# A change to a kernel

A Trainium2 kernel in raw Bass for eight cores. Each change is traced through the code before it is run; then its result is given, and at the end why.

## The inputs

From the reference program:

~~~python
D_MODEL = 1024
BATCH = 4
SEQ = 4096
DEPTH = 2
DEC_BATCH = 32
DEC_SEQ = 32
PAST_LEN = 4096
CHUNK = 64
N_MIXERS = 2
N_ATTN_LAYERS = (DEPTH + 1) // 2
N_GMLP_LAYERS = DEPTH // 2
HEAD_DIM = 64
N_HEADS = D_MODEL // HEAD_DIM
N_KV_HEADS = 4
GQA_GROUP = N_HEADS // N_KV_HEADS
WINDOW = 128
WIN_CHUNKS = WINDOW // CHUNK
QKV_DIM = (N_HEADS + 2 * N_KV_HEADS) * HEAD_DIM
GMLP_CHUNK = 128
GMLP_HALF = 3 * D_MODEL
GMLP_GROUPS = 8
GMLP_GROUP_DIM = GMLP_HALF // GMLP_GROUPS
D_FF = 4 * D_MODEL
PLE_DIM = 256
EPS = 1e-6
NEG_INF = -1e30
kernel_name = 'hybrid_swa_sink_gmlp_stream_step'
def setup_inputs(seed: int = 0) -> dict:
    key = jax.random.key(seed)
    ks = jax.random.split(key, 24)
    f32 = jnp.float32
    nrm = lambda k, shape, scale: jax.random.normal(k, shape, f32) * scale
    win_rows = min(WINDOW, PAST_LEN)
    return {
        'x_prompt': nrm(ks[0], (BATCH, SEQ, D_MODEL), 1.0),
        'x_sample': nrm(ks[1], (DEC_BATCH, DEC_SEQ, D_MODEL), 1.0),
        'p_prompt': nrm(ks[2], (DEPTH, BATCH, SEQ, PLE_DIM), 1.0),
        'p_sample': nrm(ks[3], (DEPTH, DEC_BATCH, DEC_SEQ, PLE_DIM), 1.0),
        'cache_k': nrm(ks[4], (N_ATTN_LAYERS, DEC_BATCH, win_rows, N_KV_HEADS, HEAD_DIM), 1.0),
        'cache_v': nrm(ks[5], (N_ATTN_LAYERS, DEC_BATCH, win_rows, N_KV_HEADS, HEAD_DIM), 1.0),
        'g_mix': 1.0 + nrm(ks[6], (DEPTH, D_MODEL), 0.05),
        'g_ffn': 1.0 + nrm(ks[7], (DEPTH, D_MODEL), 0.05),
        'g_ple': 1.0 + nrm(ks[8], (DEPTH, D_MODEL), 0.05),
        'attn_w_qkv': nrm(ks[9], (N_ATTN_LAYERS, D_MODEL, QKV_DIM), D_MODEL ** -0.5),
        'attn_q_norm': 1.0 + nrm(ks[10], (N_ATTN_LAYERS, HEAD_DIM), 0.05),
        'attn_k_norm': 1.0 + nrm(ks[11], (N_ATTN_LAYERS, HEAD_DIM), 0.05),
        'attn_sinks': nrm(ks[12], (N_ATTN_LAYERS, N_HEADS), 1.0),
        'attn_w_o': nrm(ks[13], (N_ATTN_LAYERS, N_HEADS * HEAD_DIM, D_MODEL), (N_HEADS * HEAD_DIM) ** -0.5),
        'gmlp_w_uv': nrm(ks[14], (N_GMLP_LAYERS, D_MODEL, 2 * GMLP_HALF), D_MODEL ** -0.5),
        'gmlp_v_norm': 1.0 + nrm(ks[15], (N_GMLP_LAYERS, GMLP_HALF), 0.05),
        'gmlp_w_s': nrm(ks[16], (N_GMLP_LAYERS, GMLP_GROUPS, GMLP_CHUNK, GMLP_CHUNK), 0.5 * GMLP_CHUNK ** -0.5),
        'gmlp_b_s': 1.0 + nrm(ks[17], (N_GMLP_LAYERS, GMLP_GROUPS, GMLP_CHUNK), 0.02),
        'gmlp_w_out': nrm(ks[18], (N_GMLP_LAYERS, GMLP_HALF, D_MODEL), GMLP_HALF ** -0.5),
        'ffn_w1': nrm(ks[19], (DEPTH, D_MODEL, D_FF), D_MODEL ** -0.5),
        'ffn_w2': nrm(ks[20], (DEPTH, D_FF, D_MODEL), D_FF ** -0.5),
        'ple_w_proj': nrm(ks[21], (DEPTH, PLE_DIM, D_MODEL), PLE_DIM ** -0.5),
        'ple_w_gate': nrm(ks[22], (DEPTH, D_MODEL, D_MODEL), D_MODEL ** -0.5),
    }
~~~

## The kernel

This version passes the check below. Parts that the changes do not touch are left out, as marked.

~~~python
from contextlib import ExitStack
import numpy as np
import concourse.bass as bass
import concourse.mybir as mybir
from concourse.bass_utils import run_bass_kernel_spmd
F32 = mybir.dt.float32
BF16 = mybir.dt.bfloat16
AF = mybir.ActivationFunctionType
ALU = mybir.AluOpType
AX = mybir.AxisListType
EPS = 1e-6
N_HEADS = 16
SLOPES = [2.0 ** (-8.0 * (h + 1) / N_HEADS) for h in range(N_HEADS)]
NEG = -32768.0
NST = 2
TPS = 8
TP = TPS * 128
TMAX = TP + 128
NTOK = NST * TP + 128
NWB = 6
SLOT = 4096
AW = 73728 // 2
CN_G = 0
CN_QK = 48
CN_QS = 50
CN_SINK = 58
CN_VG = 74
CN_N = 98
GCOL = {"n0": 0, "nh": 0, "gn": 8, "fn0": 16, "fn1": 24, "pn0": 32, "pn1": 40}
def groups_of(st):
    return [(0, 512), (512, 512)] + ([(TP, 128)] if st == NST - 1 else [])
def tiles_of(t0, n):
    return range(t0 // 128, (t0 + n) // 128)
def by_chunk(ph, gi):
    return ph in ("gn", "n0", "nh")
def pooled(ph, gi):
    return ph == "nh" or ph == "n0" and gi != 0
def norm_tail(st, ph, gi, lag=0):
    out = [[] for _ in range(lag)] + [([] if by_chunk(ph, gi) else [("nm", st, ph, gi)]) + [("rs", st, ph, gi)]]
    if not ph.startswith("fn"):
        out += [[("ap", st, ph, gi, c), ("ap", st, ph, gi, c + 1)] for c in range(0, 8, 2)]
    return out
def unslot(slots):
    return [s for slot in slots for s in slot]
def pairwise(x, y):
    n = max(len(x), len(y))
    return [(x[i] if i < len(x) else []) + (y[i] if i < len(y) else []) for i in range(n)]
def merged(*parts):
    live = [[list(p), float(t), 0.0] for p, t in parts]
    out = []
    while live:
        s = min(live, key=lambda x: x[2] / x[1])
        if not s[0]:
            live.remove(s)
            continue
        steps, cost = s[0].pop(0)
        s[2] += cost
        out += steps
    return out
def flat(bundles):
    return [s for steps, _ in bundles for s in steps]
def small(gi):
    return gi in ("h", 2)
def head_job(kind, st, gi, c):
    return (kind, st, gi, c // 4 * 4 if small(gi) else c)
def qkv_bundles(st, gi, n, halo=False):
    out, wait = [], []
    if small(gi):
        jobs = [("kp", st, gi, 0)] + ([] if halo else [("qp", st, gi, 0), ("qp", st, gi, 4)])
        for j in jobs:
            out.append(([j + (0,)] + wait, 2048))
            out.append(([j + (1,)], 2048))
            wait = [("hb",) + j]
            if j[0] == "kp":
                out.append(([("vp", st, gi, 0 if halo else TPS)] + wait, 2048))
                wait = []
        return out + [([], 1024), (wait, 0)]
    lag = 2 if gi == 0 else 1
    for c in [("kp", st, gi, p) for p in range(2)]:
        out.append(([c + (0,), c + (1,)], 8 * n))
        wait.append(("hb",) + c)
    for t in tiles_of(*groups_of(st)[gi]):
        out.append(([("vp", st, gi, t)] + wait[:1], 8 * 256))
        wait = wait[1:]
    for q in [("qp", st, gi, c) for c in range(8)]:
        due = len(wait) - lag + 1
        out.append(([q + (0,)] + wait[:max(due, 0)] + [q + (1,)], 8 * n))
        wait = wait[max(due, 0):] + [("hb",) + q]
    out += [([w], 512) for w in wait]
    return out
def pooled_norm(st, ph, gi):
    out = [[("psq", st, ph, gi, c)] for c in range(2)]
    out += [[("nm", st, ph, gi, c)] + ([("psq", st, ph, gi, c + 2)] if c < 6 else []) for c in range(8)]
    return out + norm_tail(st, ph, gi)
def doubled(slots):
    return [slots[i] + (slots[i + 1] if i + 1 < len(slots) else []) for i in range(0, len(slots), 2)]
def threaded(bundles, slots, first):
    out = []
    for i, (steps, cost) in enumerate(bundles):
        j = i - first
        out.append((steps + (slots[j] if 0 <= j < len(slots) else []), cost))
    return out + [(x, 512) for x in slots[max(0, len(bundles) - first):]]
def attn_bundles(st, tiles):
    units = [(t, g) for t in tiles for g in range(4)]
    out = []
    for i in range(len(units) + 3):
        if i < len(units):
            for half in range(2):
                out.append(([("sc", st) + units[i] + (half,)], 1024))
        if 2 <= i < len(units) + 2:
            out.append(([("pv", st) + units[i - 2]], 1024))
        if i >= 3 and units[i - 3][1] == 3:
            out.append(([("tr", st, units[i - 3][0])], 1024))
    return out
def sample_bundles(st):
    out = []
    for g in range(4):
        out += [([("ss", st, g, kt)], 1024) for kt in range(2)]
        if g:
            out.append(([("spv", st, g - 1)], 1300))
    out += [([], 1024), ([("spv", st, 3)], 1300), ([], 1024), ([("tr", st, TPS)], 1024)]
    return out
def wo_bundles(st, gi, n, wait=()):
    out = []
    for dc in range(8):
        out.append(([("wo", st, gi, dc, 0)], 4 * max(n, 128)))
        steps = [("wo", st, gi, dc, 1), ("cp", st, "fn0", gi, dc), ("sq", st, "fn0", gi, dc)]
        if dc == 1:
            steps += wait
        out.append((steps, 4 * max(n, 128)))
    return out, unslot(norm_tail(st, "fn0", gi))
def blocks8(kind, st, tag, ph, ng):
    seq = [(dc, gi) for dc in range(6) for gi in range(ng)] + [(dc, gi) for gi in range(ng) for dc in (6, 7)]
    out, wait = [], []
    for dc, gi in seq:
        out.append((kind, st) + tag + (dc, gi))
        out += wait
        if kind == "wx":
            out.append(("cp", st, ph, gi, dc))
        out.append(("sq", st, ph, gi, dc))
        wait = unslot(norm_tail(st, ph, gi)) if dc == 7 and gi == 0 else []
    return out, [norm_tail(st, ph, gi, gi if ng == 3 else 1) for gi in range(1, ng)]
def ffn_steps(st, l, wait):
    ng = len(groups_of(st))
    out = []
    for f in range(32):
        for gi in range(ng):
            out.append(("w1", st, l, f, gi))
            out += wait.pop(0) if wait else []
    more, tails = blocks8("w2", st, (l,), "pn%d" % l, ng)
    return out + more, tails
def ple_bundles(st, l, gi, n, wait):
# ... lines 153 to 163 left out
    if l == 1:
        return out, []
    tail = norm_tail(st, "gn", gi)
    return out, [[("sq", st, "gn", gi, 7)], [("nm", st, "gn", gi, 6)], [("nm", st, "gn", gi, 7)] + tail[0]] + tail[1:]
def gate_bundles(st, l, tails):
    grp = groups_of(st)
    out, wait = [], tails[0]
    late = []
    if len(tails) > 1:
        wait, late = pairwise(wait, tails[1][:3]), tails[1][3:]
    for gi in range(len(grp)):
        bundles, wait = ple_bundles(st, l, gi, grp[gi][1], pairwise(wait, late) if gi == 1 else wait)
        out += [list(steps) for steps, _ in bundles]
    return out, wait
def rv_tiles(s):
    return [TPS] if s[2] == 2 else list(range(TPS))
def gmlp_steps(st, wait):
    grp = groups_of(st)
    ng = len(grp)
    out = []
    for gi in range(ng):
        for j in range(2):
            for t in tiles_of(*grp[gi]):
                out.append(("vv", st, gi, j, t))
                out += wait.pop(0) if wait else []
    order = [2, 0, 1] if ng == 3 else [0, 1]
    for j in range(2, 8):
        for gi in order:
            out += [("vv", st, gi, j, t) for t in tiles_of(*grp[gi])]
            if j == 7 and gi == 2:
                out.append(("rv", st, gi))
    queue = []
    for g in range(8):
        for j in range(3):
            for gi in range(ng):
                out.append(("uu", st, g, j, gi))
                if (g, j, gi) == (0, 0, 1):
                    out.append(("rv", st, 0))
                queue.append(("sp", st, g, j, gi))
                if len(queue) > 6:
                    out.append(queue.pop(0))
    out += queue
    more, tails = blocks8("wx", st, (), "fn1", ng)
    return out + more, unslot_pairs(tails)
def unslot_pairs(tails):
    wait = []
    for t in tails:
        wait = pairwise(wait, t)
    return wait
def stage_order(st):
    last = st == NST - 1
    grp = groups_of(st)
    ng = len(grp)
    out = [("begin", st)]
    if st == 0:
        out.append(("clear", 0))
        for c in range(8):
            out += [("sq", 0, "n0", 0, c), ("nm", 0, "n0", 0, c)]
        out += unslot(norm_tail(0, "n0", 0))
        out += flat(threaded(qkv_bundles(0, 0, 512), doubled(pooled_norm(0, "nh", "h")), 9))
        out += flat(qkv_bundles(0, "h", 128, halo=True))
        rest = [(slot, 1600) for slot in pooled_norm(0, "n0", 1)]
    else:
        qkv = threaded(qkv_bundles(st, 0, 512), doubled(pooled_norm(st, "n0", 2)), 0)
        out += flat(threaded(qkv, pooled_norm(st, "n0", 1), 4))
        rest = []
    rest += qkv_bundles(st, 1, 512)
    out += merged((attn_bundles(st, range(0, 4)), 58000), (rest, 74000 if st else 92000))
    wo, wait = wo_bundles(st, 0, 512)
    if last:
        wo = qkv_bundles(st, 2, 128) + wo
    out += merged((attn_bundles(st, range(4, 8)), 58000), (wo, 45000 if last else 33000))
    wo, wait = wo_bundles(st, 1, 512, wait)
    if not last:
        out.append(("halo", st))
        out += flat(wo)
    else:
        out += merged((sample_bundles(st), 18000), (wo, 33000))
        wo, wait = wo_bundles(st, 2, 128, wait)
        out += flat(wo)
    steps, tails = ffn_steps(st, 0, [[], wait])
    out += steps
    gates, wait = gate_bundles(st, 0, tails)
    out += unslot(gates)
    steps, wait = gmlp_steps(st, wait)
    out += steps
    steps, tails = ffn_steps(st, 1, wait)
    out += steps
    gates, _ = gate_bundles(st, 1, tails)
    if not last:
        gates[1].append(("clear", 1))
        for c in range(8):
            gates[3 + c].append(("sq", 1, "n0", 0, c))
            gates[5 + c].append(("nm", 1, "n0", 0, c))
        for i, slot in enumerate(norm_tail(1, "n0", 0)):
            gates[(12, 13, 14, 14, 15)[i]] += slot
    return out + unslot(gates)
ORDER = [s for st in range(NST) for s in stage_order(st)]
class Count:
    def __init__(self):
        self.n = 0
        self.at = {}
    def mark(self, key):
        self.n += 1
        self.at[key] = self.n
    def __getitem__(self, key):
        return self.at[key]
WBLOCKS = []
for _st in range(NST):
    WBLOCKS += [("wkv", _st), ("wq0", _st), ("wq1", _st), ("wo0", _st), ("wo1", _st)]
    for _l in range(2):
        if _l == 1:
            WBLOCKS += [("v%d" % j, _st) for j in range(8)]
            WBLOCKS += [("u%d" % j, _st) for j in range(8)]
            WBLOCKS += [("x%d" % j, _st) for j in range(8)]
        WBLOCKS += [("a%d%d" % (_l, j), _st) for j in range(8)]
        WBLOCKS += [("b%d%d" % (_l, j), _st) for j in range(8)]
        WBLOCKS += [("p%d" % _l, _st), ("g%d0" % _l, _st), ("g%d1" % _l, _st)]
WIDX = {b: i for i, b in enumerate(WBLOCKS)}
def weights_of(s):
    k, st = s[0], s[1]
    if k in ("kp", "vp"):
        return ["wkv"]
    if k == "qp":
        return ["wq%d" % (s[3] // 4)]
    if k == "wo":
        return ["wo%d" % (s[3] // 4)]
    if k == "w1":
        return ["a%d%d" % (s[2], s[3] // 4)]
    if k == "w2":
        return ["b%d%d" % (s[2], s[3])]
    if k == "pg":
        return ["p%d" % s[2], "g%d%d" % (s[2], s[4] // 4)]
    if k == "vv":
        return ["v%d" % s[3]]
    if k == "uu":
# ... lines 300 to 303 left out
BANK = {}
FULL = {}
STAT = Count()
SQ = Count()
RING = {}
RINGREL = {}
PSQ = Count()
PRING = {}
SU = Count()
ACCREL = {}
RS = Count()
AP = Count()
NA = Count()
RH = Count()
AD = Count()
ADREL = {}
HID = Count()
H = Count()
PU = {}
PUREL = {}
PR = Count()
US = Count()
SSQ = Count()
RVD = Count()
RVA = Count()
GN = Count()
VG = Count()
WLAST = {}
def tabulate():
    used = [0] * 8
    filled = [0] * 8
    ring = {}
    def take(key, banks, name=None):
        name = name or tuple(banks)
        i = ring.get(name, 0)
        ring[name] = i + 1
        b = banks[i % len(banks)]
        used[b] += 1
        BANK[key] = (b, used[b])
        if key[0] not in ("rs", "hb"):
            filled[b] += 1
            FULL[key] = filled[b]
    pool = None
    pu = 0
    holder = {}
    user = {}
    nring = 0
    for s in ORDER:
        k, st = s[0], s[1]
        if k == "begin":
            pool = [0, 1, 2]
        elif k == "sq":
            SQ.mark(s)
            region = (2 if s[3] == "h" else s[3], s[2].startswith("pn"))
            if by_chunk(*s[2:4]):
                nring += 1
                RING[s] = nring
                RINGREL[nring] = ("nm",) + s[1:]
            elif s[4] == 0:
                ACCREL[s] = user.get(region)
            else:
                SU.mark(s)
                nring += 1
                RING[s] = nring
                RINGREL[nring] = s if s[4] < 7 else ("nm",) + s[1:4]
            if s[4] == 7 and region[1] and not by_chunk(*s[2:4]):
                user[region] = s
        elif k == "psq":
            PSQ.mark(s)
            PRING[PSQ.n] = ("nm",) + s[1:]
        elif k == "cp":
            NA.mark(s)
        elif k == "nm":
            bank = 5 if s[2] == "nh" else 3 if s[2] == "fn0" else 3 + s[3]
            if s[:4] == ("nm", 0, "n0", 1):
                bank = 2
            if len(s) == 4 or s[4] == 0:
                take(("rs",) + s[1:4], [bank])
            STAT.mark(s)
        elif k == "rs":
            RS.mark(s)
        elif k == "ap":
            AP.mark(s)
            user[2 if s[3] == "h" else s[3], False] = s
        elif k in ("kp", "qp"):
            if s[4] == 0:
                take(s[:4], [0, 1, 2, 6, 7] if s[2] == 0 else [0, 1] if s[2] == 2 else pool)
            else:
                hb = ("hb",) + s[:4]
                SQ.mark(hb)
                nring += 1
                RING[hb] = nring
                RINGREL[nring] = hb
        elif k == "hb":
            take(s, [3])
            STAT.mark(s)
            RH.mark(s)
            AD.mark(s)
            ADREL[AD.n] = ("job", s[1:])
        elif k == "vp":
            take(s, [0, 1, 2, 6, 7] if s[2] == 0 else [0, 1] if s[2] == 2 else pool)
        elif k == "sc":
            take(s, [4, 5] if s[2] < 4 else [4, 5, 2])
            PU[s] = (pu // 2 % 4, pu % 2)
            PUREL[s] = holder.get(PU[s])
            holder[PU[s]] = ("pv",) + s[1:4]
            pu += 1
        elif k in ("pv", "spv"):
            take(s, [6, 7])
        elif k == "tr":
            take(s, [6, 7])
        elif k == "ss":
            take(s, [4, 5, 2])
            if s[3]:
                PU[s] = (s[2], 0)
                PUREL[s] = holder.get(PU[s])
            else:
                PUREL[s] = ("spv", st, s[2] - 2) if s[2] >= 2 else None
        elif k == "wo":
            if s[4] == 0:
                take(s[:4], [0, 1])
        elif k == "w1":
            pool = [0, 1, 2, 6, 7]
            take(s, pool)
            AD.mark(s)
            HID.mark(s)
            ADREL[AD.n] = ("hid", s)
        elif k == "w2":
            take(s, pool)
            H.mark(s)
            user[s[4], False] = s
        elif k == "pg":
            take(s + ("p",), pool)
            take(s + ("g",), pool)
            AD.mark(s)
            H.mark(s)
            ADREL[AD.n] = ("h", s)
        elif k == "vv":
            take(s, pool)
            SSQ.mark(s)
        elif k == "rv":
# ... lines 445 to 452 left out
        elif k == "uu":
            take(s, pool)
            US.mark(s)
        elif k == "sp":
            take(s, pool)
            PR.mark(s)
        elif k == "wx":
            take(s, pool)
        job = {"pg": s + ("g",)}.get(k, s[:4] if k in ("kp", "qp", "wo") else s)
        for name in weights_of(s):
            WLAST[name, st] = job
tabulate()
UKEY = {n: s[1:] for s, n in US.at.items()}
def build_program():
    nc = bass.Bass("TRN2", target_bir_lowering=False)
    def din(name, shape):
        return nc.dram_tensor(name, list(shape), F32, kind="ExternalInput").ap()
    def dout(name, shape):
        return nc.dram_tensor(name, list(shape), F32, kind="ExternalOutput").ap()
    xT = din("xT", [128, 8, NTOK])
    xhT = din("xhT", [128, 8, 128])
    pTd = din("pTd", [2, 128, 2, NTOK])
    ckz = din("ckz", [128, 4, 4, 128])
# ... lines 476 to 502 left out
    def sem(name):
        return es.enter_context(nc.semaphore(name))
    def sb(name, shape, dt):
        return es.enter_context(nc.sbuf_tensor(name, list(shape), dt))
# ... lines 507 to 514 left out
    bias4 = sb("bias4", [128, 6, 128], BF16)
# ... lines 516 to 532 left out
    pb = [es.enter_context(nc.psum_tensor(f"pb{i}", [128, 512], F32)) for i in range(8)]
    def carve(lo, shape, dt):
# ... lines 535 to 538 left out
        else:
            ap = arena[:, lo // 2:lo // 2 + n]
            assert lo + 2 * n <= 2 * AW
        if len(shape) == 2:
            ap = ap.rearrange("p (a b) -> p a b", a=shape[0])
        elif len(shape) == 3:
            ap = ap.rearrange("p (a b c) -> p a b c", a=shape[0], b=shape[1])
        return ap
# ... lines 547 to 552 left out
    hTh = carve(46720, [8, 128], F32)
# ... lines 554 to 562 left out
    SLB = 9 * 384 * 2
# ... lines 564 to 596 left out
    kvi = sem("kv_cleared")
    wl = [sem(f"w_loaded{i}") for i in range(NWB)]
    xl = [[sem(f"x_loaded{gi}_{c}") for c in range(8)] for gi in range(3)]
    ys = [[sem(f"y_stored{gi}_{c}") for c in range(8)] for gi in range(2)]
    ys2 = sem("y_stored2")
    xpl = [sem(f"xp_loaded{c}") for c in range(8)]
    cnl = sem("cn_loaded")
    hhl = sem("halo_x_loaded")
    bl = sem("bias_loaded")
    pl = sem("p_loaded")
    wsl = sem("spatial_loaded")
# ... lines 608 to 611 left out
    N_INI = 9
    def span_all(st):
        return TP + (128 if st == NST - 1 else 0)
    P_LOADS = {(0, 0): 16, (0, 1): 32, (1, 0): 48, (1, 1): 64}
    def xcount(st, gi):
        return 16 * (st + 1) if gi < 2 else 16
    def wslot(name, st):
        i = WIDX[name, st]
        return i % NWB, 16 * (i // NWB + 1)
    def wview(name, st, a, b):
        return wring[WIDX[name, st] % NWB][:, 0:a * b].rearrange("p (c f) -> p c f", c=a)
    def hview(s, c):
        _, st, ph, gi = s[:4]
        t0, n = (0, 128) if gi == "h" else groups_of(st)[gi]
        if ph == "nh":
            return hTh[:, c, :]
        if ph == "n0" and st == 1 and gi == 0:
            return xp[:, c, :]
        return hT[:, c, t0:t0 + n]
    def rsview(ph, gi, t0, n):
        return rs_t[:, TP:TP + 128] if ph == "nh" else rs_t[:, t0:t0 + n]
    def accview(st, ph, gi):
        if ph.startswith("pn"):
            return adr[gi][:] if gi < 2 else acc2
        t0, n = (TP, 128) if gi == "h" else groups_of(st)[gi]
        return rs_t[:, t0:t0 + n]
    def span(st, gi):
        return (0, 128) if gi == "h" else groups_of(st)[gi]
    def kjob(st, t, g):
        if t < 0:
            return head_job("kp", 0, "h", g // 2)
        return head_job("kp", st, gi_of(st, t), g // 2)
    def vjob(st, t):
        if t < 0:
            return ("vp", 0, "h", 0)
        return ("vp", st, next(i for i, x in enumerate(groups_of(st)) if t in tiles_of(*x)), t)
    def head_cols(job):
        kind, st, gi, _ = job
        return (256 if kind == "kp" else 512) if small(gi) else span(st, gi)[1]
    def gi_of(st, t):
        return next(i for i, x in enumerate(groups_of(st)) if t in tiles_of(*x))
    def kv_of(st, t, g):
        if t < 0:
            return khal[:, g, :], vhal[:, g, :]
        return kz[:, g, t * 128:(t + 1) * 128], va[:, t, g, :]
    def pe_program():
        pe = nc.tensor
        seen = set()
        def first(key):
            new = key not in seen
            seen.add(key)
            return new
        def weights(name, st, a, b):
            if first((name, st)):
                slot, value = wslot(name, st)
                pe.wait_ge(wl[slot], value)
            return wview(name, st, a, b)
        def bank(job):
            b, n = BANK[job]
            if n > 1:
                pe.wait_ge(ev[b], n - 1)
            return pb[b], full[b]
        def evicted(job):
            if first(("evicted", job)):
                b, n = BANK[job]
                pe.wait_ge(ev[b], n)
        def normed(st, ph, gi, c):
            if first(("ap", st, ph, gi, c)):
                pe.wait_ge(aps, AP["ap", st, ph, gi, c])
        def copied(st, ph, gi, c):
            if first(("cp", st, ph, gi, c)):
                pe.wait_ge(nas, NA["cp", st, ph, gi, c])
        pe.wait_ge(inis, N_INI)
        for s in ORDER:
            k, st = s[0], s[1]
            if k == "nm":
# ... lines 688 to 691 left out
                if use > 1 and chunk in ((), (0,)):
                    pe.wait_ge(ev[b], use - 1)
                sq = ("sq", st, ph, gi) + (chunk or (7,))
                if pooled(ph, gi):
                    i = PSQ[("psq",) + sq[1:]]
# ... lines 697 to 704 left out
                pe.matmul(pb[b][:, 0:n], ones_d[:], x[:, 0:n], start=chunk in ((), (0,)), stop=chunk in ((), (7,))).then_inc(stat, 1)
            elif k in ("kp", "qp"):
                _, _, gi, c, half = s
                t0, n = span(st, gi)
                w = weights(weights_of(s)[0], st, 8, 512)
                if half == 0:
                    out, done = bank(s[:4])
                else:
                    b, _ = BANK[s[:4]]
                    out, done = pb[b], full[b]
                f0 = c % 4 * 128
                if small(gi):
                    many = 1 if k == "kp" else 2
                    todo = [(i, kc) for i in range(many * half, many * half + many) for kc in range(8)]
                else:
                    todo = [(0, kc) for kc in range(4 * half, 4 * half + 4)]
                for i, kc in todo:
                    normed(st, "nh" if gi == "h" else "n0", gi, kc)
                    x = nTh[:, kc, :] if gi == "h" else nT[:, kc, t0:t0 + n]
                    f = f0 + 128 * i
                    ins = pe.matmul(out[:, i * n:(i + 1) * n], w[:, kc, f:f + 128], x, start=(kc == 0), stop=(kc == 7))
                if half:
                    ins.then_inc(done, 1)
            elif k == "hb":
                n = head_cols(s[1:])
                out, _ = bank(s)
                pe.wait_ge(sqs, SQ[s])
                pe.matmul(out[:, 0:n], blk1[:], sqr[(RING[s] - 1) % 3][:, 0:n], start=True, stop=True).then_inc(stat, 1)
            elif k == "vp":
                _, _, gi, t = s
                w = weights("wkv", st, 8, 512)
                out, done = bank(s)
                for kc in range(8):
                    normed(st, "nh" if gi == "h" else "n0", gi, kc)
                    x = nTh[:, kc, :] if gi == "h" else nT[:, kc, t * 128:(t + 1) * 128]
                    ins = pe.matmul(out[:, 0:256], x, w[:, kc, 256:512], start=(kc == 0), stop=(kc == 7))
                ins.then_inc(done, 1)
            elif k == "sc":
                _, _, t, g, half = s
                if st == 0 and t == 0:
                    if first("bias"):
                        pe.wait_ge(bl, 16)
                if first(("kv", st)):
                    pe.wait_ge(kvi, 2 + 3 * st)
                if t == 0 and st == 1 and first("halo"):
                    pe.wait_ge(halos, 2)
                pbi = 2 if (st == 0 and t == 0) else 0
                out, done = bank(s)
                pe.matmul(out[:], identb[:], bias4[:, pbi:pbi + 2, :].rearrange("p a b -> p (a b)").unsqueeze(1).to_broadcast([128, 2, 256]), start=True, stop=False)
                for hl in range(2):
                    c = (g // 2) * 4 + 2 * half + hl
                    evicted(head_job("qp", st, gi_of(st, t), c))
                    for kt in range(2):
                        if t - 1 + kt >= 0 or st == 0:
                            evicted(kjob(st, t - 1 + kt, g))
                        o = hl * 256 + kt * 128
                        ins = pe.matmul(out[:, o:o + 128], kv_of(st, t - 1 + kt, g)[0], qT[:, c, t * 128:(t + 1) * 128], start=False, stop=(hl == 1 and kt == 1))
                ins.then_inc(done, 1)
            elif k == "pv":
                _, _, t, g = s
                out, done = bank(s)
                for kt in range(2):
                    if t - 1 + kt >= 0 or st == 0:
                        evicted(vjob(st, t - 1 + kt))
                for hh in range(4):
                    sc = ("sc", st, t, g, hh // 2)
                    evicted(sc)
                    slot, half = PU[sc]
                    for kt in range(2):
                        o = (hh % 2) * 256 + kt * 128
                        ins = pe.matmul(out[:, hh * 65:(hh + 1) * 65], Pu[slot][:, half, o:o + 128], kv_of(st, t - 1 + kt, g)[1], start=(kt == 0), stop=(kt == 1))
                ins.then_inc(done, 1)
            elif k == "ss":
                _, _, g, kt = s
                t = TPS
                if first("cache"):
                    pe.wait_ge(kcl, 80)
                out, done = bank(s)
                c0 = g // 2 * 4
                pe.matmul(out[:], identb[:], bias4[:, 4 + (kt == 0), :].unsqueeze(1).to_broadcast([128, 4, 128]), start=True, stop=False)
                evicted(head_job("qp", st, gi_of(st, t), c0))
                if kt:
                    evicted(kjob(st, t, g))
                    ins = pe.matmul(out[:].rearrange("p (h q) -> p h q", h=4), kz[:, g, t * 128:(t + 1) * 128], qT[:, c0:c0 + 4, t * 128:(t + 1) * 128], start=False, stop=True)
                else:
                    oq = out[:].rearrange("p (h b q) -> p h b q", h=4, b=4)
# ... lines 791 to 794 left out
            elif k == "spv":
                _, _, g = s
                out, done = bank(s)
                evicted(vjob(st, TPS))
                for kt in range(2):
                    evicted(("ss", st, g, kt))
                slot, half = PU["ss", st, g, 1]
                for hh in range(4):
                    for kt in range(5):
                        x = pz[g % 2][:, kt * 512 + hh * 128:kt * 512 + (hh + 1) * 128] if kt < 4 else Pu[slot][:, half, hh * 128:(hh + 1) * 128]
                        v = vca[:, kt, g, :] if kt < 4 else va[:, TPS, g, :]
                        ins = pe.matmul(out[:, hh * 65:(hh + 1) * 65], x, v, start=(kt == 0), stop=(kt == 4))
                ins.then_inc(done, 1)
            elif k == "tr":
                _, _, t = s
                sample = t == TPS
                for g in range(4):
                    evicted(("spv", st, g) if sample else ("pv", st, t, g))
                out, done = bank(s)
                bv = out[:].bitcast(BF16)
                ot = otok[0 if sample else t % 2]
# ... lines 816 to 818 left out
            elif k == "wo":
# ... lines 820 to 824 left out
                if half == 0:
                    out, done = bank(s[:4])
                else:
                    b, _ = BANK[s[:4]]
# ... lines 829 to 833 left out
            elif k == "w1":
                _, _, l, f, gi = s
                t0, n = span(st, gi)
                w = weights("a%d%d" % (l, f // 4), st, 8, 512)
                out, done = bank(s)
                for kc in range(8):
                    copied(st, "fn%d" % l, gi, kc)
                    ins = pe.matmul(out[:, 0:n], w[:, kc, f % 4 * 128:(f % 4 + 1) * 128], nT[:, kc, t0:t0 + n], start=(kc == 0), stop=(kc == 7))
                ins.then_inc(done, 1)
            elif k == "w2":
                _, _, l, dc, gi = s
                t0, n = span(st, gi)
                w = weights("b%d%d" % (l, dc), st, 32, 128)
                out, done = bank(s)
                for f in range(32):
                    if f in (0, 28, 29, 30, 31) and first(("hid", st, l, gi, f)):
                        pe.wait_ge(hids, HID["w1", st, l, f if f else 27, gi])
                    ins = pe.matmul(out[:, 0:n], w[:, f, :], hid[:, f, t0:t0 + n], start=(f == 0), stop=(f == 31))
                ins.then_inc(done, 1)
            elif k == "pg":
                _, _, l, gi, dc = s
                t0, n = span(st, gi)
                wp = weights("p%d" % l, st, 2, 1024)
                if first(("pT", st, l)):
                    pe.wait_ge(pl, P_LOADS[st, l])
                out, done = bank(s + ("p",))
                for kc in range(2):
                    ins = pe.matmul(out[:, 0:n], wp[:, kc, dc * 128:(dc + 1) * 128], pT[:, kc, t0:t0 + n], start=(kc == 0), stop=(kc == 1))
                ins.then_inc(done, 1)
                wg = weights("g%d%d" % (l, dc // 4), st, 8, 512)
                out, done = bank(s + ("g",))
                for kc in range(8):
                    normed(st, "pn%d" % l, gi, kc)
                    ins = pe.matmul(out[:, 0:n], wg[:, kc, dc % 4 * 128:(dc % 4 + 1) * 128], nT[:, kc, t0:t0 + n], start=(kc == 0), stop=(kc == 7))
                ins.then_inc(done, 1)
            elif k == "vv":
                _, _, gi, j, t = s
                w = weights("v%d" % j, st, 8, 384)
                out, done = bank(s)
                for kc in range(8):
                    normed(st, "gn", gi, kc)
                    ins = pe.matmul(out[:, 0:384], nT[:, kc, t * 128:(t + 1) * 128], w[:, kc, :], start=(kc == 0), stop=(kc == 7))
                ins.then_inc(done, 1)
            elif k == "uu":
                _, _, g, j, gi = s
                t0, n = span(st, gi)
                w = weights("u%d" % g, st, 8, 384)
                out, done = bank(s)
                for kc in range(8):
                    ins = pe.matmul(out[:, 0:n], w[:, kc, j * 128:(j + 1) * 128], nT[:, kc, t0:t0 + n], start=(kc == 0), stop=(kc == 7))
                ins.then_inc(done, 1)
            elif k == "sp":
                _, _, g, j, gi = s
                t0, n = span(st, gi)
                out, done = bank(s)
                if first("spatial"):
                    pe.wait_ge(setup2, 2)
                for i, t in enumerate(tiles_of(t0, n)):
                    if first(("gn", st, t)):
                        pe.wait_ge(gns, GN[st, t])
# ... lines 894 to 906 left out
    def act_program():
        act = nc.scalar
        def square(key, src, n):
            i = RING[key]
            if i > 3:
                user = RINGREL[i - 3]
                if user[0] == "sq":
                    act.wait_ge(sus, SU[user])
                else:
                    act.wait_ge(stat, STAT[user])
            act.activation(sqr[(i - 1) % 3][:, 0:n], src, AF.Square).then_inc(sqs, 1)
        def ad_slot(key):
            i = AD[key]
            if i > 3:
                how, of = ADREL[i - 3]
                if how == "job":
                    b, n = BANK[of]
                    act.wait_ge(ev[b], n)
                elif how == "hid":
                    act.wait_ge(hids, HID[of])
                else:
                    act.wait_ge(hs, H[of])
            return adr[(i - 1) % 3]
# ... lines 930 to 932 left out
        for s in ORDER:
            k, st = s[0], s[1]
            if k == "sq":
# ... lines 936 to 951 left out
                if c == 0 and not by_chunk(ph, gi):
                    if ph == "fn1" and st == NST - 1:
                        act.wait_ge(gst, 128)
                    if ph.startswith("pn"):
                        act.wait_ge(hids, HID["w1", st, int(ph[2]), 31, len(groups_of(st)) - 1])
                    user = ACCREL[s]
                    if user and user[0] == "ap":
# ... lines 959 to 973 left out
            elif k == "rs":
# ... lines 975 to 978 left out
                act.wait_ge(stat, STAT[("nm", st, ph, gi) + ((7,) if by_chunk(ph, gi) else ())])
                act.activation(r, pb[b][:, 0:n], AF.Ln, bias=epsb[:], scale=1.0).then_inc(ev[b], 1)
                act.wait_ge(ev[b], use)
                act.activation(r, r, AF.Exp, scale=(-1.0 if ph.startswith("fn") else -0.5)).then_inc(rss, 1)
# ... lines 983 to 988 left out
            elif k == "hb":
# ... lines 990 to 992 left out
                act.wait_ge(stat, STAT[s])
                act.activation(r[:, 0:n], pb[b][:, 0:n], AF.Ln, bias=epsb[:], scale=1.0).then_inc(ev[b], 1)
                act.wait_ge(ev[b], use)
                act.activation(r[:, 0:n], r[:, 0:n], AF.Exp, scale=-0.5).then_inc(rhs_, 1)
# ... lines 997 to 1043 left out
            elif k == "rv":
                tl = rv_tiles(s)
                v = rsv_t[:, tl[0]:tl[-1] + 1]
                act.wait_ge(rvd, RVD[st, tl[-1]])
                act.activation(v, v, AF.Ln, bias=epsb[:], scale=1.0 / 3072).then_inc(rva, 1)
                act.wait_ge(rva, RVA[s + ("ln",)])
                act.activation(v, v, AF.Exp, scale=-0.5).then_inc(rva, 1)
# ... lines 1051 to 1058 left out
    def dve_program():
# ... lines 1060 to 1074 left out
        for s in ORDER:
# ... lines 1076 to 1197 left out
            elif k == "sp":
# ... lines 1199 to 1207 left out
                x = pb[b][:, 0:n].rearrange("p (t i) -> p t i", i=i)
                bias = bbc[:, g * 128:g * 128 + i].unsqueeze(1).to_broadcast([128, n // i, i])
                dve.scalar_tensor_tensor(sg[:, 0:n].rearrange("p (t i) -> p t i", i=i), x, cnt[:, CN_VG + cc:CN_VG + cc + 1], bias, ALU.mult, ALU.add).then_inc(ev[b], 1)
                dve.wait_ge(ev[b], use)
                ub, un = BANK[("uu",) + s[1:]]
# ... lines 1213 to 1215 left out
    def pool_program():
# ... lines 1217 to 1219 left out
        pool.affine_select(out=adr[0][:, 0:128], in_=adr[0][:, 0:128], pattern=[[-1, 128]], compare_op=ALU.not_equal, fill=1.0, base=0, channel_multiplier=1).then_inc(pinis, 1)
        source = {"wkv": w_kv, "wq0": w_q[0], "wq1": w_q[1], "wo0": w_o[0], "wo1": w_o[1]}
        for j in range(8):
            source.update({"v%d" % j: w_v[j], "u%d" % j: w_u[j], "x%d" % j: w_x[j]})
# ... lines 1224 to 1227 left out
        def load_p(st, l):
            n = span_all(st)
            pool.dma_start(out=pT[:, :, 0:n], in_=pTd[l, :, :, st * TP:st * TP + n]).then_inc(pl, 16)
        def load_block(i):
# ... lines 1232 to 1242 left out
            if i == 0:
                for c in range(2):
                    pool.wait_ge(xl[0][c], 16)
            pool.dma_start(out=wview(name, st, a, f), in_=src).then_inc(wl[i % NWB], 16)
        for i in range(3):
            load_block(i)
        pool.dma_start(out=bias4[:], in_=cbias).then_inc(bl, 16)
        after = {("psq", 0, "n0", 1, 7): [3, 4, 5]}
        for i in range(NWB, len(WBLOCKS)):
            job = WLAST[WBLOCKS[i - NWB]]
            job = job[:-1] if job[0] == "pg" else job
            if WBLOCKS[i] in (("wo0", 1), ("wo1", 1), ("a00", 1)):
                job = ("psq", 1, "n0", 1, 7)
            after.setdefault(job, []).append(i)
        for s in ORDER:
# ... lines 1258 to 1267 left out
            elif s == ("tr", NST - 1, 0):
# ... lines 1269 to 1271 left out
                pool.wait_ge(kvi, 5)
                for b4 in range(4):
                    pool.dma_start(out=vca[:, b4, :, 0:64], in_=cvv[:, b4, :, :]).then_inc(kcl, 16)
                pool.wait_ge(aps, AP["ap", NST - 1, "n0", 0, 7])
                for i in range(2):
                    pool.memset(pz[i], 0.0).then_inc(pzs, 1)
            elif s[0] == "psq":
                _, st, ph, gi, c = s
                n = span(st, gi)[1]
                i = PSQ[s]
                if i > 2:
                    pool.wait_ge(stat, STAT[PRING[i - 2]])
                if ph == "nh":
                    pool.wait_ge(hhl, 16)
                else:
                    pool.wait_ge(xl[gi][c], xcount(st, gi))
                pool.tensor_tensor(tph[(i - 1) % 2][:, 0:n], hview(s, c), hview(s, c), ALU.mult).then_inc(psqs, 1)
            if s[0] == "sq" and s[4] > 0 and not by_chunk(*s[2:4]):
                _, st, ph, gi, c = s
                n = span(st, gi)[1]
                x = sqr[(RING[s] - 1) % 3][:, 0:n]
                pool.wait_ge(sqs, SQ[s])
                if c > 1:
                    pool.wait_ge(sus, SU["sq", st, ph, gi, c - 1])
                pool.tensor_tensor(x if c == 7 else accview(st, ph, gi), accview(st, ph, gi), x, ALU.add).then_inc(sus, 1)
            job = s[:4] if s[0] in ("qp", "wo") and s[4] else s
            for i in after.pop(job, []):
                load_block(i)
                if i == NWB - 1:
                    load_p(0, 0)
        assert not after
    def sp_program():
        sp = nc.sync
        def load_x(st, gi, c):
            t0, n = groups_of(1)[gi]
            sp.dma_start(out=hT[:, c, t0:t0 + n], in_=xT[:, c, st * TP + t0:st * TP + t0 + n]).then_inc(xl[gi][c], 16)
        sp.dma_start(out=cnt[:], in_=cn).then_inc(cnl, 16)
        for c in range(8):
            load_x(0, 0, c)
        sp.wait_ge(wl[WIDX["wq0", 0]], 16)
        sp.dma_start(out=hTh, in_=xhT).then_inc(hhl, 16)
        sp.wait_ge(wl[WIDX["wq1", 0]], 16)
        for c in range(8):
            load_x(0, 1, c)
        for c in range(8):
            sp.wait_ge(xl[1][c], 16)
        sp.dma_start(out=wsf, in_=wsT.rearrange("s p g i -> p s g i")).then_inc(wsl, 16)
        sp.dma_start(out=trl, in_=trilT).then_inc(wsl, 16)
        sp.dma_start(out=bbc[:], in_=bsd.partition_broadcast(128)).then_inc(wsl, 16)
        sp.dma_start(out=nks0, in_=ck[:, 32:128, :]).then_inc(outs, 16)
        sp.dma_start(out=nvs0, in_=cv[:, 32:128, :]).then_inc(outs, 16)
        for c in range(8):
            load_x(1, 2, c)
        for s in ORDER:
            k, st = s[0], s[1]
            if k == "vp" and s[2] != "h" and st == NST - 1 and s[3] >= TPS - 1:
                i = s[3] - TPS + 1
                sp.wait_ge(nvst, i + 1)
                sp.dma_start(out=nvs1 if i else nvp, in_=stg[i]).then_inc(outs, 16)
            elif k == "hb" and s[1:] == ("kp", NST - 1, 2, 0):
                sp.wait_ge(kfs, 4)
                sp.dma_start(out=nkT, in_=kf32).then_inc(outs, 16)
            elif k == "rv" and s[2] == 2:
                for j in range(8):
                    sp.wait_ge(vgs, j + 1)
                    sp.dma_start(out=gvs[:, j * 384:(j + 1) * 384], in_=vgr[j]).then_inc(gst, 16)
            elif k == "vv" and s == ("vv", NST - 1, 0, 2, 0):
                sp.wait_ge(aps, AP["ap", st, "gn", 2, 7])
                for j in range(8):
                    sp.dma_start(out=vgr[j], in_=vgd[j * 384:(j + 1) * 384].partition_broadcast(128)).then_inc(vgl, 16)
            elif k == "w2" and s == ("w2", 0, 1, 7, 1):
                sp.wait_ge(hs, H[s])
                for c in range(8):
                    sp.dma_start(out=xp[:, c, :], in_=xT[:, c, TP:TP + 512]).then_inc(xpl[c], 16)
            elif k == "pg" and s[2] == 1:
                _, _, _, gi, dc = s
                t0, n = span(st, gi)
                sp.wait_ge(hs, H[s])
                sp.dma_start(out=yT[:, dc, st * TP + t0:st * TP + t0 + n], in_=hT[:, dc, t0:t0 + n]).then_inc(ys[gi][dc] if gi < 2 else ys2, 16)
                if st == 0 and dc >= 2:
                    for c in range(dc - 2, dc - 1 if dc < 7 else 8):
                        sp.wait_ge(ys[gi][c], 16)
                        load_x(1, gi, c)
        for gi in range(2):
# ... lines 1356 to 1382 left out
_PROG = {}
def make_in_maps(inp, n_cores):
# ... lines 1385 to 1389 left out
    def kblocks(w, cols):
        k, n = w.shape
        return np.ascontiguousarray(w.reshape(k // 128, 128, n // cols, cols).transpose(2, 1, 0, 3))
# ... lines 1393 to 1403 left out
    qk = np.stack([np.tile(f(inp["attn_q_norm"])[0], 2), np.tile(f(inp["attn_k_norm"])[0], 2)], 1)
# ... lines 1405 to 1413 left out
    for core in range(n_cores):
# ... lines 1415 to 1418 left out
        m["xT"] = tok(np.concatenate([xp[b, hf * half:(hf + 1) * half], xs1], 0))
        m["xhT"] = tok(xp[b, half - 128:half]) if hf == 1 else np.zeros((128, 8, 128), np.float32)
        m["pTd"] = np.stack([tok(np.concatenate([pp[l, b, hf * half:(hf + 1) * half], ps_[l, 4 * core:4 * core + 4].reshape(128, 256)], 0)) for l in range(2)])
        ckc = ckk[4 * core:4 * core + 4]
# ... lines 1423 to 1446 left out
    for core in range(n_cores):
# ... lines 1448 to 1463 left out
def kernel(**inputs):
    n_cores = 8
    if "p" not in _PROG:
        _PROG["p"] = build_program()
    nc = _PROG["p"]
    in_maps = make_in_maps(inputs, n_cores)
    res = run_bass_kernel_spmd(nc, in_maps, core_ids=list(range(n_cores)))
    return assemble(res.results, n_cores)
~~~

## The check

Each version is built for the chip and then run in the instruction-level simulator with its race detector on. The run must end, and the outputs must be finite and agree with the reference within bounds. A version can fail by a data race, a semaphore race, a deadlock, NaN or inf, wrong values, a read of memory that it has not written, or a refusal by the build. The simulator fills memory that was never written with NaN and refuses most reads of bytes that still belong to an earlier tile.

## Change 1, to the kernel above

~~~diff
--- before.py
+++ after.py
@@ -220,15 +220,17 @@
         for c in range(8):
             out += [("sq", 0, "n0", 0, c), ("nm", 0, "n0", 0, c)]
         out += unslot(norm_tail(0, "n0", 0))
-        out += flat(threaded(qkv_bundles(0, 0, 512), doubled(pooled_norm(0, "nh", "h")), 9))
-        out += flat(qkv_bundles(0, "h", 128, halo=True))
-        rest = [(slot, 1600) for slot in pooled_norm(0, "n0", 1)]
+        qkv = qkv_bundles(0, 0, 512)
+        slots = pooled_norm(0, "n0", 1)
+        out += flat(threaded(qkv, slots[:len(qkv) - 8], 8))
+        rest = [(slot, 1600) for slot in slots[len(qkv) - 8:] + doubled(pooled_norm(0, "nh", "h"))]
+        rest += qkv_bundles(0, "h", 128, halo=True)
     else:
-        qkv = threaded(qkv_bundles(st, 0, 512), doubled(pooled_norm(st, "n0", 2)), 0)
-        out += flat(threaded(qkv, pooled_norm(st, "n0", 1), 4))
+        slots = pooled_norm(st, "n0", 1) + doubled(norm_tail(st, "n0", 2)[1:])
+        out += flat(threaded(qkv_bundles(st, 0, 512), slots, 0))
         rest = []
     rest += qkv_bundles(st, 1, 512)
-    out += merged((attn_bundles(st, range(0, 4)), 58000), (rest, 74000 if st else 92000))
+    out += merged((attn_bundles(st, range(0, 4) if st else (1, 2, 3, 0)), 58000), (rest, 74000 if st else 92000))
     wo, wait = wo_bundles(st, 0, 512)
     if last:
         wo = qkv_bundles(st, 2, 128) + wo
@@ -257,6 +259,9 @@
             gates[5 + c].append(("nm", 1, "n0", 0, c))
         for i, slot in enumerate(norm_tail(1, "n0", 0)):
             gates[(12, 13, 14, 14, 15)[i]] += slot
+        for i, slot in enumerate(pooled_norm(1, "n0", 2)[:10]):
+            gates[2 + i] += slot
+        gates[12] += norm_tail(1, "n0", 2)[0]
     return out + unslot(gates)
 ORDER = [s for st in range(NST) for s in stage_order(st)]
 class Count:
@@ -374,7 +379,7 @@
         elif k == "cp":
             NA.mark(s)
         elif k == "nm":
-            bank = 5 if s[2] == "nh" else 3 if s[2] == "fn0" else 3 + s[3]
+            bank = 2 if s[2] == "nh" else 3 if s[2] == "fn0" else 3 + s[3]
             if s[:4] == ("nm", 0, "n0", 1):
                 bank = 2
             if len(s) == 4 or s[4] == 0:
@@ -387,7 +392,7 @@
             user[2 if s[3] == "h" else s[3], False] = s
         elif k in ("kp", "qp"):
             if s[4] == 0:
-                take(s[:4], [0, 1, 2, 6, 7] if s[2] == 0 else [0, 1] if s[2] == 2 else pool)
+                take(s[:4], [0, 1, 6, 7] if s[2] == 0 else [0, 1] if s[2] == 2 else pool)
             else:
                 hb = ("hb",) + s[:4]
                 SQ.mark(hb)
@@ -401,7 +406,7 @@
             AD.mark(s)
             ADREL[AD.n] = ("job", s[1:])
         elif k == "vp":
-            take(s, [0, 1, 2, 6, 7] if s[2] == 0 else [0, 1] if s[2] == 2 else pool)
+            take(s, [2, 5] if s[2] == 0 else [0, 1] if s[2] == 2 else [2])
         elif k == "sc":
             take(s, [4, 5] if s[2] < 4 else [4, 5, 2])
             PU[s] = (pu // 2 % 4, pu % 2)
@@ -1308,11 +1313,10 @@
         sp.dma_start(out=cnt[:], in_=cn).then_inc(cnl, 16)
         for c in range(8):
             load_x(0, 0, c)
-        sp.wait_ge(wl[WIDX["wq0", 0]], 16)
-        sp.dma_start(out=hTh, in_=xhT).then_inc(hhl, 16)
         sp.wait_ge(wl[WIDX["wq1", 0]], 16)
         for c in range(8):
             load_x(0, 1, c)
+        sp.dma_start(out=hTh, in_=xhT).then_inc(hhl, 16)
         for c in range(8):
             sp.wait_ge(xl[1][c], 16)
         sp.dma_start(out=wsf, in_=wsT.rearrange("s p g i -> p s g i")).then_inc(wsl, 16)
~~~

### Trace

1. Hunks in the diff's order.
   - `stage_order`, st 0: n0 group 1 is pooled during the qkv of group 0. The halo norm `nh` and the halo qkv move into `rest`, beside attention.
   - `stage_order`, st 1: group 1's slots thread from bundle 0, and group 2 keeps only its `ap` slots.
   - The attention order for st 0 becomes `(1, 2, 3, 0)`.
   - `gates` of st 0 gain the pooled norm of `(1, "n0", 2)` and its `rs`.
   - `tabulate`: `nh` moves from bank 5 to bank 2. kp/qp of group 0 use banks 0, 1, 6, 7. vp of group 0 uses 2, 5 and vp of other large groups or the halo uses 2.
   - `sp_program`: the `hTh` load moves behind the group 1 loads.

2. Slot counts. `pooled_norm` gives 2 + 8 + 1 + 4 = 15 slots. `qkv_bundles(0, 0, 512)` gives 2 kp, 4 vp, 8 qp and the trailing `hb` entries. With lag 2, each qp leaves one `hb` pending before its own is appended, so two trail, making 16 bundles. `slots[:8]` lands on bundles 8 to 15: psq 0, psq 1, then nm 0 to 5. The remaining seven slots go to `rest`. No slot is lost or doubled.

3. Bank 2 in st 0. vp tiles 0 to 3 take 2, 5, 2, 5 in bundles 2 to 5, before nm 0 of n0/1 takes bank 2 in bundle 10. The order of taking afterwards is n0/1, `nh`, then the kp, vp and qp of `rest`. Does a user of bank 2 open while the n0/1 sum is unfinished? kp/qp of group 0 no longer include bank 2, and attention tiles below 4 use `[4, 5]`, 6 and 7. Inside `rest` the order is sequential, and each new use waits `pe.wait_ge(ev[b], n - 1)`. Bank 2 closes.

4. Bank 5. vp of group 0 ends with its second use there. `sc` then takes 4 and 5 under `bank(job)`, which waits for eviction. `nh` has left bank 5, so the halo sum does not meet the scores. This closes as well.

5. Is the halo K and V issued on the PE before tile 0 asks for it? `rest` begins with 7 × 1600 and 8 × 1600, which is 24000. The halo bundles follow, with vp issued after 24000 + 2 × 2048, or about 0.31 of 92000. Tile 0 is units 12 to 15 in the attention list. Before its first score lie 12 units at about 3072, plus transposes, roughly 0.65 of 58000. `evicted(kjob(0, -1, g))` therefore waits on work already issued. No PE self-wait arises here.

6. The gates hunk. `pooled_norm(1, "n0", 2)[:10]` is psq 0, psq 1, then eight nm slots, laid at gates 2 to 11. The `rs` goes to gate 12, whose index the old code already used. Bank 3 + 2 = 5 is outside the pool 0, 1, 2, 6, 7 that pg uses, and gn/n0 group 0 and 1 use 3 and 4. The `rs` writes `rs_t[:, TP:TP+128]`, columns that two-group stage 0 does not use at that point. psq waits `xl[2][c]` ≥ 16, and `load_x(1, 2, c)` issues this early from SP. The pool's two-slot ring follows `PRING`, which is rebuilt from ORDER. This closes.

7. The `hTh` load. psq for `nh` waits `hhl` ≥ 16, and SP issues the load after group 1's transfers. Those wait only on `wl` of wq1, so the load does reach its issue. The writer precedes the first reader by semaphore.

8. The new tile order on the PE. The first score issued is now `("sc", 0, 1, 0, 0)`. The printed branch is:
   `if st == 0 and t == 0:` / `if first("bias"):` / `pe.wait_ge(bl, 16)`.
   For t = 1 it is not entered. `pbi` is then 0, and the PE at once runs `pe.matmul(out[:], identb[:], bias4[:, pbi:pbi + 2, :]...)`. So tiles 1, 2 and 3 read `bias4` before any wait on `bl`. Tile 0, the last of the four, performs the wait.

9. Does another wait order that read behind the load? The writer is `pool.dma_start(out=bias4[:], in_=cbias).then_inc(bl, 16)`, issued after blocks 0, 1 and 2.
   - `wl` waits met by then cover wkv, wq0 and wq1. Those DMAs are issued earlier and finish on their own semaphores, so they say nothing of the bias.
   - `psqs` comes from pool instructions that follow the DMA's issue. Issue is not completion.
   - `kvi` ≥ 2 belongs to the clearing of K and V, and `ev` counts belong to other banks' evictions.
   - The Trainium skill's DMA page states that the ordering available is the completion semaphore, and that being on one queue does not order two DMAs.
   The printed lines have no `bl` wait except the one inside `t == 0`. In the old order, tile 0 came first and that wait covered all later reads. Under the new order the read of `bias4` is unordered with its DMA write.

10. Could an unseen line cover it? Parts of the PE `nm` branch and of `pool_program` are left out. No printed line there waits on `bl`, and the diff adds no wait. The dependence on tile 0 being first is explicit in the printed branch.

11. Other order-dependent code: `otok[0 if sample else t % 2]` is now used in order 1, 0, 1, 0 and then tile 4 again takes slot 0, directly after tile 0. The vector-side reuse waits for `otok` are left out. If they are keyed to t − 2, tile 2 would wait on tile 0's transpose, or tile 4 would skip it. No verdict rests on this. `PU` and `PUREL` are rebuilt from ORDER and follow the new sequence.

12. Stage 1 hunk. Group 2's `ap` slots, doubled to two, follow group 1's 15 slots, 17 in all over 15 bundles with lag 2 on group 0 (about 16). `threaded` appends any overflow. The group 2 kp/qp come later, after the first two attention parts, so `normed` waits on issued work. The pool's `psq (1, n0, 1, 7)` key, used for deferred weight loads, still appears.

13. Weighing. Bank moves, halo timing and the early group 2 norm close by lines above. The missing `bl` wait for tiles 1 to 3 holds on every schedule as an absent ordering, whether or not the load happens to land early, and it is met at the first score. The `otok` reuse is a second possible fault behind it, resting on unseen lines. The forecast is that the race detector reports the PE's read of `bias4` against the DMA that writes it.

Verdict before the run: it fails with a data race (chance of passing: 10 in 100).

### Result

The version failed with a data race.

~~~text
RaceCondition: Single-core race (core 0)
READ(bias4) without proper synchronization with prior op WRITE(bias4) that updates bias_loaded to 16, but this READ only waited on bias_loaded >= 0. The prior op is SDMA packets on SWDGE queue 0 (qPoolDynamic) engines 0,1,2,3,4,5,6,7,8,9,10,11,12,13,14,15 (#3 on engine 0).
Prior Instruction I-264 :  PL DMACopy out=[dt.bfloat16@bias4_set:[[768, 128], [1, 768]]] in=[dt.float32@cbias_set:[[768, 128], [1, 768]]] queue=qPoolDynamic mode=Copy oob_is_err=True cce_op=AluOpType.bypass single_packet=False ant_dge_precooked=False  update:S[bias_loaded]+=16
Current Instruction I-8665 :  PE Matmult out=[dt.float32@pb4_set:[[512, 128], [1, 512]]] in=[dt.bfloat16@bias4_set:[[768, 128], [0, 2], [1, 256]], dt.bfloat16@identb_set:[[128, 128], [1, 128]]] start_tensor_calc=True stop_tensor_calc=False tile_size=(128, 128) tile_position=(0, 0) 
~~~

## Trying a fix

Steps 8 and 9 found it: I-8665 on PE reads bias4 having waited only for bias_loaded >= 0; Pool's I-264 raises it to 16. The wait must precede the first score of any tile. Separately, group 1's vp on bank 2 precedes the hb that frees a kp there.

~~~diff
--- before.py
+++ after.py
@@ -393,5 +393,5 @@
         elif k in ("kp", "qp"):
             if s[4] == 0:
-                take(s[:4], [0, 1, 6, 7] if s[2] == 0 else [0, 1] if s[2] == 2 else pool)
+                take(s[:4], [0, 1, 6, 7] if s[2] == 0 else [0, 1])
             else:
                 hb = ("hb",) + s[:4]
@@ -747,7 +747,6 @@
             elif k == "sc":
                 _, _, t, g, half = s
-                if st == 0 and t == 0:
-                    if first("bias"):
-                        pe.wait_ge(bl, 16)
+                if first("bias"):
+                    pe.wait_ge(bl, 16)
                 if first(("kv", st)):
                     pe.wait_ge(kvi, 2 + 3 * st)
~~~

The first score now waits for 16 whatever its tile. In stage 0 group 1 the second kp held bank 2, and the next vp waited for its eviction before the PE issued its hb: a deadlock hidden by the race. With kp and qp on 0 and 1, each reuse follows the earlier hb. The main risk is left-out buffer overlaps: halo work now runs beside attention, and group 2's norm beside the gates. Chance of passing: 66 in 100.

The patched version passed the check.

The pass shows that the wait and the bank edit together satisfy the check; the patched version was not run on a chip. The wait cures the race and keeps the new tile order. No run tested the need for the bank edit. The deadlock that it is meant to remove, stated flatly before the run, rests on left-out eviction lines and is only likely. Moving group 1's qp off bank 2 as well gives up a third bank that the slip did not require.

## Why change 1 failed

The deciding rule is the message's, and the Trainium skill's DMA page agrees: only the full completion count shows that a DMA's data has landed. Before the change `range(0, 4)` put tile 0 first, and the PE executes its waits in program order, so the wait under `t == 0` covered every later score. On a chip the read could take stale bytes whenever the load is late; no run shows how often.

The trace in hindsight. Step 8 decided it, and the message settles step 10's doubt about unseen lines.

Step 3, "Bank 2 closes", is probably false, and step 13's "Bank moves ... close" repeats it. Ring `(0, 1, 2)` gives the halo kp bank 0, then group 1's two kp banks 1 and 2. vp tile 4 takes `[2]` and waits for the second kp's eviction, while that kp's `hb` is issued only after vp tile 5. `ADREL` indicates that the eviction uses the result of `hb`: likely a deadlock behind the race. Stage 1 repeats it: its group 1 starts after eleven uses of that ring, so the first kp takes bank 2, and its `hb` follows vp tile 4. The patched version takes these kp jobs off bank 2 in both stages, but no run had the wait without the bank edit.

Step 12: "over 15 bundles" is 16, so one slot overflows; "after the first two attention parts" is wrong, since group 2's qkv is merged with tiles 4 to 7.

Step 11's `otok` doubt rested on left-out lines; the patched version keeps that tile order and passed.

To carry over. When a change reorders iterations, find each wait guarded by a particular index and check that the new first iteration still executes it before the first read. When it also moves PSUM banks, check that no matmul waits for a bank whose eviction needs a matmul issued later.
